# A change to a kernel

A Trainium2 kernel in raw Bass. Each change is traced through the code before it is run; then its result is given, and at the end why.

## The inputs

From the reference program:

~~~python
D_MODEL = 1024
BATCH = 1
SEQ = 512
DEPTH = 1
D_MIX = D_MODEL
M_HEADS = 4
M_HEAD_DIM = 128
D_MLSTM = M_HEADS * M_HEAD_DIM
D_GMLP = D_MIX - D_MLSTM
G_GROUPS = 4
G_DIM = D_GMLP // G_GROUPS
CHUNK = 128
CONV_K = 4
N_EXPERTS = 32
TOP_K = 4
D_FF = D_MODEL
SWIGLU_LIMIT = 7.0
SWIGLU_ALPHA = 1.702
MOE_BLOCK = 128
EPS = 1e-6
PROJ_SIZES = (D_MLSTM, D_MLSTM, D_MLSTM, D_MLSTM, M_HEADS, M_HEADS, D_GMLP, D_GMLP)
D_PROJ = sum(PROJ_SIZES)
kernel_name = "hybrid_mlstm_gmlp_moe"
_drawn_inputs = setup_inputs
def setup_inputs(seed: int = 0) -> dict:
    key = jax.random.key(seed)
    ks = jax.random.split(key, 24)
    nrm = lambda k, shape, s: jax.random.normal(k, shape, jnp.float32) * s
    L = DEPTH
    return {
        "x": nrm(ks[0], (BATCH, SEQ, D_MODEL), 1.0),
        "norm1_gain": 1.0 + nrm(ks[1], (L, D_MODEL), 0.05),
        "w_in": nrm(ks[2], (L, D_MODEL, D_PROJ), D_MODEL ** -0.5),
        "conv_qk": nrm(ks[3], (L, CONV_K, 2 * D_MLSTM), CONV_K ** -0.5),
        "b_igate": nrm(ks[4], (L, M_HEADS), 0.1),
        "b_fgate": jnp.linspace(3.0, 6.0, M_HEADS, dtype=jnp.float32)[None] + nrm(ks[5], (L, M_HEADS), 0.1),
        "mlstm_norm_gain": 1.0 + nrm(ks[6], (L, M_HEADS, M_HEAD_DIM), 0.05),
        "gmlp_ln_gain": 1.0 + nrm(ks[7], (L, D_GMLP), 0.05),
        "w_spatial": nrm(ks[8], (L, G_GROUPS, CHUNK, CHUNK), CHUNK ** -0.5),
        "b_spatial": 1.0 + nrm(ks[9], (L, G_GROUPS, CHUNK), 0.1),
        "gmlp_out_gain": 1.0 + nrm(ks[10], (L, D_GMLP), 0.05),
        "w_out": nrm(ks[11], (L, D_MIX, D_MODEL), D_MIX ** -0.5),
        "norm2_gain": 1.0 + nrm(ks[12], (L, D_MODEL), 0.05),
        "w_router": nrm(ks[13], (L, D_MODEL, N_EXPERTS), D_MODEL ** -0.5),
        "b_router": nrm(ks[14], (L, N_EXPERTS), 0.01),
        "w_up": nrm(ks[15], (L, N_EXPERTS, D_MODEL, 2 * D_FF), D_MODEL ** -0.5),
        "b_up": nrm(ks[16], (L, N_EXPERTS, 2 * D_FF), 0.02),
        "w_down": nrm(ks[17], (L, N_EXPERTS, D_FF, D_MODEL), D_FF ** -0.5),
        "b_down": nrm(ks[18], (L, N_EXPERTS, D_MODEL), 0.02),
        "final_gain": 1.0 + nrm(ks[19], (D_MODEL,), 0.05),
    }
def setup_inputs(seed=0):
    import zlib
    import numpy as np
    out = dict(_drawn_inputs(seed))
    spreads = {}
    factors = {'b_igate': 64.0, 'b_up': 6.246, 'b_down': 7.218}
    for name, (base, spread) in spreads.items():
        noise = np.random.default_rng([zlib.crc32(name.encode()), seed]).standard_normal(out[name].shape)
        drawn = base * np.exp(spread * noise) if base else spread * noise
        out[name] = __import__('jax').numpy.asarray(drawn.astype(out[name].dtype))
    for name, factor in factors.items():
        out[name] = (out[name] * factor).astype(out[name].dtype)
    return out
~~~

## The kernel

This version passes the check below. Parts that the changes do not touch are left out, as marked.

~~~python
import concourse.bass as bass
from concourse import mybir
from contextlib import ExitStack
f32 = mybir.dt.float32
f16 = mybir.dt.float16
i32 = mybir.dt.int32
u32 = mybir.dt.uint32
ALU = mybir.AluOpType
ACT = mybir.ActivationFunctionType
AXX = mybir.AxisListType.X
P = 128
T = 512
D = 1024
NT = T // P
NK = D // P
H = 4
HD = 128
DH = H * HD
NE = 32
TOPK = 4
BT = 32
NBMAX = T * TOPK // BT + NE
NROW = (T + BT) * H
YROW = (T * TOPK + BT) * H
QC = D // H
# ... lines 26 to 29 left out
def hybrid_layer(nc, x, norm1_gain, w_in, conv_qk, b_igate, b_fgate, mlstm_norm_gain, gmlp_ln_gain,
# ... lines 31 to 33 left out
    with ctx:
        def sb(name, shape, dt=f32):
            return ctx.enter_context(nc.sbuf_tensor(name, shape, dt))
        def sem(name):
            return ctx.enter_context(nc.semaphore(name))
        def sems(name, n):
            return [sem(f"{name}{i}") for i in range(n)]
# ... lines 41 to 44 left out
        W = [sb("W0", [P, WSZ]), sb("W1", [P, WSZ])]
# ... lines 46 to 53 left out
        idx_tab = sb("idx_tab", [P, NBMAX], u32)
        gate_tab = sb("gate_tab", [P, NBMAX + 1])
        order_tab = sb("order_tab", [P, NE], i32)
        base_tab = sb("base_tab", [P, NE + 3], i32)
        idx_g = sb("idx_g", [P, 1], u32)
        idx_s = sb("idx_s", [P, 1], u32)
        half = sb("half", [P, H])
        misc = sb("misc", [P, 3624])
# ... lines 62 to 65 left out
        xg, xT, ysb = m(QC), m(QC), m(QC)
# ... lines 67 to 86 left out
        st = m(64)
        R = W[1]
        xnT = R[:, 0:4096].rearrange("p (k t) -> p k t", k=NK)
        HT = R[:, 0:2048].rearrange("p (b k t) -> p b k t", b=2, k=NK)
        HS = R[:, 2048:4096].rearrange("p (b n) -> p b n", b=2)
        qkpre = R[:, 4096:8216].rearrange("p (f t) -> p f t", f=8)
        WT = R[:, 4096:6144].rearrange("p (c n) -> p c n", c=NT)
        kw = R[:, 6144:7680].rearrange("p (c n) -> p c n", c=3)
        logits = misc[:, 1024:1152].rearrange("p (c n) -> p c n", c=NT)
        qkT = R[:, 8216:12312].rearrange("p (f t) -> p f t", f=8)
        osig = R[:, 12312:14360].rearrange("p (c n) -> p c n", c=NT)
        sigtmp = R[:, 12312:13336].rearrange("p (b n) -> p b n", b=2)
        ug = R[:, 14360:16408].rearrange("p (c n) -> p c n", c=NT)
        vg = R[:, 16408:18456].rearrange("p (c n) -> p c n", c=NT)
        G = R[:, 18456:24576]
# ... lines 102 to 108 left out
        n2row = G[:, 0:1024]
# ... lines 110 to 120 left out
        S = W[0][:, 2 * UPH:3 * UPH]
        xres = S[:, 0:4096].rearrange("p (c n) -> p c n", c=NT)
        hcat = S[:, 4096:8192].rearrange("p (c n) -> p c n", c=NT)
        vsqj = G[:, 2056:2568]
        sq1k = misc[:, 0:1024]
# ... lines 126 to 131 left out
        def r(n):
            off[0] += n
            return R[:, off[0] - n:off[0]]
# ... lines 135 to 142 left out
        Mk = r(128).rearrange("p (c e) -> p c e", c=NT)
        pos = r(128).rearrange("p (c e) -> p c e", c=NT)
        iota_i = r(96).bitcast(i32)
        iota_f = r(96)
        tokm_i = r(16).bitcast(i32)
        tokm = r(16)
        part_i = r(4).bitcast(i32)
        partf = r(4)
# ... lines 151 to 159 left out
        before = r(36)
# ... lines 161 to 163 left out
        Mk16 = r(64).bitcast(f16).rearrange("p (c e) -> p c e", c=NT)
        ones16, stri16 = r(64).bitcast(f16), r(64).bitcast(f16)
        iota16 = r(48).bitcast(f16)
        lo16, hi16 = r(8).bitcast(f16), r(8).bitcast(f16)
        U16 = r(256).bitcast(f16).rearrange("p (a t) -> p a t", a=16)
        UT16 = r(256).bitcast(f16).rearrange("p (a t) -> p a t", a=16)
        G16 = r(768).bitcast(f16).rearrange("p (a g) -> p a g", a=16)
        Ug = r(512).rearrange("p (a t) -> p a t", a=16)
# ... lines 172 to 178 stand in the diff
        assert off[0] <= 14336
        B = [ctx.enter_context(nc.psum_tensor(f"B{i}", [P, 512], f32)) for i in range(8)]
        s_tile = sems("s_tile", NT)
        s_late_e, s_before, s_place, s_atp, s_order = (sem("s_late_e"), sem("s_before"), sem("s_place"), sem("s_atp"),
                                                       sem("s_order"))
        s_gb, s_gtab, s_small_tab, s_spread, s_g32 = (sem("s_gb"), sem("s_gtab"), sem("s_small_tab"), sem("s_spread"),
                                                      sem("s_g32"))
        s_rows, s_wg, s_small, s_late = sem("s_rows"), sem("s_wg"), sem("s_small"), sem("s_late")
        s_grp = sems("s_grp", 6)
        s_wo, s_xres = sem("s_wo"), sem("s_xres")
        s_const = sem("s_const")
        s_xsq, s_xs, s_xT, s_xTe = sem("s_xsq"), sem("s_xs"), sem("s_xT"), sem("s_xTe")
        s_rT, s_rTe = sem("s_rT"), sem("s_rTe")
        s_gates, s_gneg, s_gln, s_lf = sem("s_gates"), sem("s_gneg"), sem("s_gln"), sem("s_lf")
        s_btok, s_rtok, s_rbT, s_q, s_tq, s_tqe = (sem("s_btok"), sem("s_rtok"), sem("s_rbT"), sem("s_q"),
                                                  sem("s_tq"), sem("s_tqe"))
        s_proj, s_pev = sem("s_proj"), sem("s_pev")
        s_conv, s_sig, s_qk = sem("s_conv"), sem("s_sig"), sem("s_qk")
        s_vnm, s_vsq, s_vh = sem("s_vnm"), sem("s_vsq"), sem("s_vh")
        s_wspT, s_wspe, s_wspm = sem("s_wspT"), sem("s_wspe"), sem("s_wspm")
        s_sp, s_hg, s_hsq, s_hgr = sem("s_sp"), sem("s_hg"), sem("s_hsq"), sem("s_hgr")
        s_nm, s_s, s_k = sem("s_nm"), sem("s_s"), sem("s_k")
        s_at, s_e, s_wt, s_kw = sem("s_at"), sem("s_e"), sem("s_wt"), sem("s_kw")
        s_p, s_nd = sem("s_p"), sem("s_nd")
        s_xc, s_lsq, s_hm = sem("s_xc"), sem("s_lsq"), sem("s_hm")
        s_hT, s_hTe, s_out, s_h, s_h2, s_hs = (sem("s_hT"), sem("s_hTe"), sem("s_out"), sem("s_h"), sem("s_h2"),
                                              sem("s_hs"))
        s_nT, s_nTe, s_lg, s_lge = sem("s_nT"), sem("s_nTe"), sem("s_lg"), sem("s_lge")
        s_rowst = sems("s_rowst", NT)
        s_trash = sem("s_trash")
        s_rc, s_v8, s_ex = sem("s_rc"), sem("s_v8"), sem("s_ex")
        s_mk, s_cnt, s_nbb, s_bb, s_ug, s_tabs, s_tab = (sem("s_mk"), sem("s_cnt"), sem("s_nbb"), sem("s_bb"),
# ... lines 211 to 216 stand in the diff
        m_u = sems("m_u", 4)
        m_z, m_gl, m_sg, m_lc, m_t, m_act, m_aT = (sem(n) for n in ("m_z", "m_gl", "m_sg", "m_lc", "m_t", "m_act",
                                                                   "m_aT"))
        m_yh = sem("m_yh")
        m_y, m_yb, m_ys, m_sc, m_is, m_ig = sem("m_y"), sem("m_yb"), sem("m_ys"), sem("m_sc"), sem("m_is"), sem("m_ig")
        f_sq, f_out, f_sum = sem("f_sq"), sem("f_out"), sem("f_sum")
        f_ready, f_y, f_r = sem("f_ready"), sem("f_y"), sem("f_r")
        s_xr, s_vr, s_hsr, s_lr, s_hr = sem("s_xr"), sem("s_vr"), sem("s_hsr"), sem("s_lr"), sem("s_hr")
        ch = {n: sem(f"chain_{n}") for n in ("dve", "pool", "act")}
        def chained(eng, name):
            n = [0]
            def link(ins):
                n[0] += 1
                ins.then_inc(ch[name], 1)
                eng.wait_ge(ch[name], n[0])
# ... lines 232 to 242 left out
        def load_bias_up(eng, par, e):
            src = b_up[0, e].rearrange("e (a j c) -> (e j) a c", j=H, c=128)
            eng.dma_start(bias_up[par][0:P:BT, :].rearrange("p (a c) -> p a c", c=128), src).then_inc(s_bu[par], 16)
        def load_bias_dn(eng, par, e):
            src = b_down[0, e].rearrange("e (j c) -> (e j) c", j=H)
            eng.dma_start(bias_dn[par][0:P:BT, :], src).then_inc(s_bd[par], 16)
        block = ctx.enter_context(nc.Block())
        @block.sync
        def _(sp):
# ... lines 252 to 264 left out
            sp.dma_start(n2row, norm2_gain.broadcast_to([P, D])).then_inc(s_n2row, 16)
            sp.wait_ge(s_proj, 24)
            for c in range(NT):
                sp.dma_start(xres[:, c, :], x[0, P * c:P * (c + 1), :]).then_inc(s_xres, 16)
# ... lines 269 to 276 left out
            for c in range(NT):
# ... lines 278 to 287 left out
                sp.wait_ge(s_hs, c + 1)
                rows = slice(P * H * c, P * H * (c + 1))
                sp.dma_start(hres[rows, :].rearrange("(p j) n -> p (j n)", j=H), xres[:, c, :]).then_inc(s_rowst[c], 16)
                sp.dma_start(hsrow[rows, :].rearrange("(p j) n -> p (j n)", j=H), HS[:, c % 2, :])\
                    .then_inc(s_rowst[c], 16)
# ... lines 293 to 295 left out
            for c in range(NT):
                sp.wait_ge(s_rowst[c], 32)
# ... lines 298 to 300 left out
            sp.wait_ge(s_gtab, 1)
# ... lines 302 to 304 left out
            with sp.Fori(1, NE // 2) as i:
                for par in range(2):
                    e = bass.ts(sp.value_load(order_tab[0:1, bass.ts(2 * i + par, 1)], min_val=0, max_val=NE - 1), 1)
# ... lines 308 to 322 left out
            done = sp.value_load(base_tab[0:1, NE - 1:NE], min_val=1, max_val=NBMAX - 1)
            sp.wait_ge(m_y, done)
            sp.nop(nofuse=True)
            sp.dma_start(grow, final_gain.rearrange("(a n) -> a n", a=1).broadcast_to([P, D]))\
# ... lines 327 to 340 left out
        def _(pool):
# ... lines 342 to 355 left out
            def rstd(col, n, done):
                link(pool.tensor_scalar(col, col, 1.0 / n, EPS, ALU.mult, ALU.add))
                pool.tensor_tensor(col, col, half[:, 0:col.shape[1]], ALU.pow).then_inc(done, 1)
            for c in range(NT):
                pool.wait_ge(s_xsq, c + 1)
                rstd(st[:, c:c + 1], D, s_xr)
# ... lines 362 to 365 left out
            def heads(c):
                pool.wait_ge(s_lsq, H * (c + 1))
                rstd(st[:, 24:28], HD, s_lr)
            def gate_in(c):
                pool.wait_ge(s_vsq, c + 1)
                rstd(st[:, 16 + c:17 + c], DH, s_vr)
            def gate_out(c):
                pool.wait_ge(s_hsq, c + 1)
                rstd(st[:, 20 + c:21 + c], DH, s_hsr)
# ... lines 375 to 380 left out
            pool.memset(misc[:, BIAS0:BIAS0 + 2 * (512 + QC)], 0.0).then_inc(s_bz, 1)
            pool.iota(iota_i, pattern=[[1, NBMAX]], base=0, channel_multiplier=0).then_inc(s_rc, 1)
            pool.iota(tokm_i, pattern=[[TOPK * P, NT], [1, TOPK]], base=-TOPK * T, channel_multiplier=TOPK)\
# ... lines 384 to 386 left out
            pool.memset(ones16, 1.0).then_inc(s_rc, 1)
# ... lines 388 to 395 left out
            for c in range(NT):
                pool.wait_ge(s_h2, c + 1)
                rstd(st[:, 40 + c:41 + c], D, s_hr)
            pool.wait_ge(s_rc, 8)
            for buf in (hres, hsrow):
                pool.dma_start(buf[T * H:NROW, :], zrow).then_inc(s_trash, 16)
# ... lines 402 to 411 stand in the diff
                                        in_offset=bass.IndirectOffsetOnAxis(ap=idx_g[:, 0:1], axis=0))\
                    .then_inc(m_xg, 16)
            def scatter(g):
                pool.tensor_copy(idx_s[:], idx_y[:, bass.ts(g, 1)]).then_inc(m_is, 1)
                pool.wait_ge(m_is, g + 1)
                pool.wait_ge(m_ys, g + 1)
                pool.nop(nofuse=True)
# ... lines 419 to 424 stand in the diff
            gather(2)
            pool.wait_ge(m_xT, 3)
            gather(3)
            pool.wait_ge(s_ytab, 1)
            scatter(0)
            with pool.Fori(4, total + 1) as g:
                pool.wait_ge(m_xT, g)
# ... lines 432 to 436 left out
            for back in (2, 1):
                g = pool.value_load(base_tab[0:1, NE + back:NE + back + 1], min_val=NE - back, max_val=NBMAX - 1 - back)
# ... lines 439 to 441 left out
            pool.wait_ge(m_sc, 16 * total)
            pool.nop(nofuse=True)
            pool.wait_ge(m_xg, 16 * total + 16)
# ... lines 445 to 450 left out
        def _(act):
            link = chained(act, "act")
            act.dma_start(wg, w_in[0, :, 2048:2056].rearrange("(k p) n -> p k n", p=P)).then_inc(s_wg, 16)
            act.dma_start(bg[:, 0:4], b_igate.broadcast_to([P, H])).then_inc(s_gb, 16)
            act.dma_start(bg[:, 4:8], b_fgate.broadcast_to([P, H])).then_inc(s_gb, 16)
            for c in range(NT):
                act.wait_ge(s_tile[c], 16)
                act.activation(qkT[:, 2 * c:2 * c + 2, :], xin[:, c, :].rearrange("p (a n) -> p a n", a=2), ACT.Square,
                               accum_out=st[:, c:c + 1]).then_inc(s_xsq, 1)
            act.dma_start(lng, gmlp_ln_gain.broadcast_to([P, DH])).then_inc(s_small, 16)
            act.dma_start(rb, b_router.broadcast_to([P, NE])).then_inc(s_small, 16)
# ... lines 462 to 466 left out
            for n in range(8):
                act.wait_ge(s_proj, n + 1)
                act.activation(qkpre[:, n, 3:515], B[n % 2][:], ACT.Copy).then_inc(s_pev, 1)
# ... lines 470 to 478 left out
            for c in range(NT):
                act.wait_ge(s_proj, 9 + c)
                act.activation(vaug[:, c, :, 0:HD], B[c % 2][:].rearrange("p (h d) -> p h d", h=H), ACT.Copy)\
# ... lines 482 to 489 left out
            def gelu_vg(c):
                act.wait_ge(s_proj, 17 + 2 * c)
                act.activation(vg[:, c, :], B[0][:], ACT.Gelu_apprx_tanh, accum_out=st[:, 8 + c:9 + c])\
# ... lines 493 to 500 left out
            def squares_vg(c):
                act.wait_ge(s_vnm, c + 1)
                after_squares()
                act.activation(vsqj, vg[:, c, :], ACT.Square, bias=st[:, 12 + c:13 + c],
                               accum_out=st[:, 16 + c:17 + c]).then_inc(s_vsq, 1)
                squares[0] = (s_vsq, c + 1)
            def squares_gating(c):
                act.wait_ge(s_hg, c + 1)
                after_squares()
                act.activation(vsqj, hcat[:, c, DH:D], ACT.Square, accum_out=st[:, 20 + c:21 + c]).then_inc(s_hsq, 1)
                squares[0] = (s_hsq, c + 1)
            def exps(c):
                act.wait_ge(s_at, c + 1)
                act.activation(AT[:, c % 2, :], AT[:, c % 2, :], ACT.Exp).then_inc(s_e, 1)
                if c < NT - 1:
                    act.wait_ge(s_k, c + 1)
                    for h in range(H):
                        act.activation(kw[:, c, HD * h:HD * (h + 1)], B[4][:, HD * h:HD * (h + 1)], ACT.Copy,
                                       scale=tq[:, 1, c, h:h + 1]).then_inc(s_kw, 1)
            def squares_heads(c):
                act.wait_ge(s_xc, c + 1)
                after_squares()
                for h in range(H):
                    act.activation(vsqj[:, HD * h:HD * (h + 1)], hcat[:, c, HD * h:HD * (h + 1)], ACT.Square,
                                   accum_out=st[:, 24 + h:25 + h]).then_inc(s_lsq, 1)
                squares[0] = (s_lsq, H * (c + 1))
            def squares_h(c):
                act.wait_ge(s_h, 2 * (c + 1))
# ... lines 529 to 534 stand in the diff
            for step, c in ((gelu_vg, 0), (squares_heads, 0), (squares_vg, 0), (gelu_u, 0), (squares_heads, 1),
                            (gelu_vg, 1), (squares_heads, 2), (squares_vg, 1), (gelu_u, 1), (squares_heads, 3),
                            (gelu_vg, 2), (squares_vg, 2), (squares_gating, 0), (gelu_u, 2), (squares_gating, 1),
                            (gelu_vg, 3), (squares_vg, 3), (squares_gating, 2), (gelu_u, 3), (squares_gating, 3),
                            (squares_h, 0), (squares_h, 1), (squares_h, 2), (squares_h, 3)):
# ... lines 540 to 542 left out
            act.wait_ge(s_ug, 1)
            act.activation(G32, G16, ACT.Copy).then_inc(s_g32, 1)
            act.wait_ge(s_tab, 1)
            total = act.value_load(base_tab[0:1, NE:NE + 1], min_val=NE, max_val=NBMAX - 1)
            with act.Fori(0, total) as g:
                act.wait_ge(m_gl, g + 1)
                act.activation(sg, z[:, 0:256], ACT.Sigmoid, scale=ALPHA).then_inc(m_sg, 1)
# ... lines 550 to 555 left out
        def _(dve):
# ... lines 557 to 560 left out
            def x_norm(c):
                dve.wait_ge(s_xr, c + 1)
                V.tensor_scalar(xin[:, c, :], xin[:, c, :], st[:, c:c + 1], None, ALU.mult).then_inc(s_xs, 1)
            x_norm(0)
            for c in range(NT):
# ... lines 566 to 572 left out
                for hf in range(2):
                    i = 2 * c + hf
                    dve.wait_ge(s_xT, i + 1)
                    V.tensor_tensor(xnT[:, 4 * hf:4 * hf + 4, P * c:P * (c + 1)],
                                    B[6 + hf][:].rearrange("p (k t) -> p k t", k=4),
                                    rowsT[:, 4 * hf:4 * hf + 4].unsqueeze(2).broadcast_to([P, 4, P]), ALU.mult)\
# ... lines 579 to 581 left out
            link(V.tensor_tensor(gf, B[4][:, 0:32].rearrange("p (c n) -> p c n", c=NT),
                                 bg.unsqueeze(1).broadcast_to([P, NT, 8]), ALU.add))
            link(V.tensor_scalar(gtmp, gf[:, :, 4:8], -1.0, None, ALU.mult))
# ... lines 585 to 588 left out
            def conv(f):
                dve.wait_ge(s_pev, f + 1)
                for j in range(4):
                    w = rowsT[:, 24 + 8 * j + f:25 + 8 * j + f]
                    if j == 0:
                        ins = V.tensor_scalar(qkT[:, f, :], qkpre[:, f, 0:T], w, None, ALU.mult)
                    else:
                        ins = V.scalar_tensor_tensor(qkT[:, f, :], qkpre[:, f, j:j + T], w, qkT[:, f, :],
                                                     ALU.mult, ALU.add)
# ... lines 598 to 600 left out
            def silu(f):
                dve.wait_ge(s_sig, f + 1)
                V.scalar_tensor_tensor(qkT[:, f, :], qkT[:, f, :], 1.0 if f < 4 else HD ** -0.5,
                                       sigtmp[:, f % 2, :], ALU.mult, ALU.mult).then_inc(s_qk, 1)
            def gates_rows():
# ... lines 606 to 617 left out
                for c in range(NT):
                    link(V.tensor_tensor(Ml[:, c:c + 1], mp[:, c:c + 1], cm[a][:, c, 191:192], ALU.max))
                    link(V.tensor_tensor(mp[:, c + 1:c + 2], Ml[:, c:c + 1], bT[:, c, P - 1:P], ALU.add))
                mpb = mp[:, 0:NT].unsqueeze(2).broadcast_to([H, NT, P])
                Mlb = Ml[:, :].unsqueeze(2).broadcast_to([H, NT, P])
                link(V.tensor_tensor(negM, cm[a][:, :, 64:192], mpb, ALU.max))
                link(V.tensor_scalar(negM, negM, -1.0, None, ALU.mult))
# ... lines 625 to 643 left out
            def vg_mean(c):
                dve.wait_ge(s_pev, 17 + 2 * c)
                V.tensor_scalar(st[:, 12 + c:13 + c], st[:, 8 + c:9 + c], -1.0 / DH, None, ALU.mult).then_inc(s_vnm, 1)
            def vg_norm(c):
                dve.wait_ge(s_vr, c + 1)
                link(V.tensor_scalar(vg[:, c, :], vg[:, c, :], st[:, 12 + c:13 + c], st[:, 16 + c:17 + c],
                                     ALU.add, ALU.mult))
                V.tensor_tensor(vg[:, c, :], vg[:, c, :], lng, ALU.mult).then_inc(s_vh, 1)
            def gating(c):
                dve.wait_ge(s_sp, c + 1)
                dve.wait_ge(s_pev, 18 + 2 * c)
                for g in range(H):
                    ins = V.scalar_tensor_tensor(hcat[:, c, DH + P * g:DH + P * (g + 1)], B[7][:, P * g:P * (g + 1)],
                                                 rowsT[:, 56 + g:57 + g], ug[:, c, P * g:P * (g + 1)], ALU.add, ALU.mult)
                ins.then_inc(s_hg, 1)
            def gating_norm(c):
                dve.wait_ge(s_hsr, c + 1)
                V.tensor_scalar(hcat[:, c, DH:D], hcat[:, c, DH:D], st[:, 20 + c:21 + c], None, ALU.mult)\
                    .then_inc(s_hgr, 1)
            def exponents(c):
# ... lines 664 to 666 left out
                for h in range(H):
                    ins = V.scalar_tensor_tensor(AT[:, c % 2, P * h:P * (h + 1)], B[2][:, P * h:P * (h + 1)],
                                                 rtok[:, H * c + h:H * c + h + 1], maskneg, ALU.add, ALU.add)
                ins.then_inc(s_at, 1)
            def weights(c):
                dve.wait_ge(s_e, c + 1)
                dve.wait_ge(s_s, c + 1)
                V.tensor_tensor(WT[:, c, :], AT[:, c % 2, :], B[3][:], ALU.mult).then_inc(s_wt, 1)
            def numerators(c):
                if c >= 1:
                    dve.wait_ge(s_hm, c)
                for h in range(H):
# ... lines 679 to 683 left out
                    else:
                        if c < NT - 1:
                            V.scalar_tensor_tensor(Cst[:, h, :], Cst[:, h, :], tq[:, 2, c, h:h + 1], b[:, 258:387],
                                                   ALU.mult, ALU.add)
                        link(V.tensor_scalar(ND[:, h, :], b[:, 129:258], tq[:, 0, c, h:h + 1], None, ALU.mult))
                        V.tensor_tensor(ND[:, h, :], ND[:, h, :], b[:, 0:129], ALU.add).then_inc(s_nd, 1)
                dve.wait_ge(s_nd, H * (c + 1))
            def heads_norm(c):
                den, neg = st[:, 28:32], st[:, 32:36]
                hc = hcat[:, c, 0:DH].rearrange("p (h d) -> p h d", h=H)
                link(V.scalar_tensor_tensor(den, ND[:, :, HD], -1.0, ND[:, :, HD], ALU.mult, ALU.max))
                link(V.tensor_tensor(den, den, tq[:, 3, c, :], ALU.max))
                link(V.reciprocal(den, den))
                link(V.tensor_tensor(hc, ND[:, :, 0:HD], den.unsqueeze(2).broadcast_to([P, H, HD]), ALU.mult))
                link(V.tensor_reduce(neg, hc, AXX, ALU.add))
                link(V.tensor_scalar(neg, neg, -1.0 / HD, None, ALU.mult))
                V.tensor_tensor(hc, hc, neg.unsqueeze(2).broadcast_to([P, H, HD]), ALU.add).then_inc(s_xc, 1)
                dve.wait_ge(s_xc, c + 1)
            def heads_gate(c):
                dve.wait_ge(s_lr, c + 1)
                for h in range(H):
                    s = slice(HD * h, HD * (h + 1))
                    ins = V.scalar_tensor_tensor(hcat[:, c, s], hcat[:, c, s], st[:, 24 + h:25 + h], osig[:, c, s],
                                                 ALU.mult, ALU.mult)
                ins.then_inc(s_hm, 1)
            def cat_evac(c):
                for hf in range(2):
                    dve.wait_ge(s_hT, 2 * c + hf + 1)
                    V.tensor_tensor(HT[:, c % 2, 4 * hf:4 * hf + 4, :], B[2 + hf][:].rearrange("p (k t) -> p k t", k=4),
                                    rowsT[:, 8 + 4 * hf:12 + 4 * hf].unsqueeze(2).broadcast_to([P, 4, P]), ALU.mult)\
                        .then_inc(s_hTe, 1)
            def residual(c, n):
                dve.wait_ge(s_out, 2 * c + n + 1)
                if c == 0 and n == 0:
# ... lines 718 to 738 stand in the diff
                    V.tensor_tensor(hnT[:, c % 2, 4 * hf:4 * hf + 4, :], B[4 + hf][:].rearrange("p (k t) -> p k t", k=4),
                                    n2g[:, 4 * hf:4 * hf + 4].unsqueeze(2).broadcast_to([P, 4, P]), ALU.mult)\
                        .then_inc(s_nTe, 1)
            def top_experts(c):
                dve.wait_ge(s_lg, c + 1)
                dve.wait_ge(s_hr, c + 1)
                V.scalar_tensor_tensor(logits[:, c, :], B[6][:, 0:NE], st[:, 40 + c:41 + c], rb, ALU.mult, ALU.add)\
# ... lines 746 to 750 left out
                link(V.tensor_tensor(OH[:, c], iota_f[:, 0:NE].unsqueeze(1).broadcast_to([P, TOPK, NE]),
                                     idxf[:, c, :].unsqueeze(2).broadcast_to([P, TOPK, NE]), ALU.is_equal))
                link(V.tensor_reduce(Mk[:, c, :], OH[:, c].rearrange("p k e -> p e k"), AXX, ALU.add))
                V.tensor_copy(Mk16[:, c, :], Mk[:, c, :]).then_inc(s_mk, 1)
# ... lines 755 to 766 left out
                step(c)
            for c in range(NT):
                residual(c, 0)
                if c + 1 < NT:
                    cat_evac(c + 1)
# ... lines 772 to 781 stand in the diff
                    V.tensor_copy(iota16, iota_i)
                    V.tensor_copy(tokm, tokm_i)
                    V.tensor_copy(spread16, ident[0:BT, 0:BT].unsqueeze(1).broadcast_to([BT, H, BT]))
                    V.tensor_copy(spread, ident[0:BT, 0:BT].unsqueeze(1).broadcast_to([BT, H, BT]))
                    V.tensor_scalar(part_i[:, 1:2], part_i[:, 0:1], 5, None, ALU.logical_shift_right)
                    link(V.tensor_scalar(part_i[:, 2:3], part_i[:, 0:1], 31, None, ALU.bitwise_and))
                    link(V.tensor_copy(partf[:, 1:3], part_i[:, 1:3]))
                    link(V.tensor_scalar(partf[:, 3:4], partf[:, 1:2], float(T * TOPK * H), None, ALU.add))
                    V.tensor_scalar(partf[:, 2:3], partf[:, 2:3], float(H), None, ALU.mult)
# ... lines 791 to 806 stand in the diff
            V.tensor_scalar(before[0:NE, 0:NE], before[0:NE, 0:NE], 0.0, 1.0, ALU.max, ALU.min).then_inc(s_before, 1)
            dve.wait_ge(s_bb, 1)
            link(V.tensor_copy(bbs[:, 0:NE], B[1][:, 0:NE]))
            link(V.scalar_tensor_tensor(pos, bbs[:, 0:NE].unsqueeze(1).broadcast_to([P, NT, NE]), float(BT),
                                        B[2][:, 0:128].rearrange("p (c e) -> p c e", c=NT), ALU.mult, ALU.add))
            link(V.tensor_tensor(OHD, OH, pos.unsqueeze(2).broadcast_to([P, NT, TOPK, NE]), ALU.mult))
            link(V.tensor_reduce(dest, OHD, AXX, ALU.add))
# ... lines 814 to 820 left out
            slots = iota16[:, 0:BT].unsqueeze(1).broadcast_to([P, 16, BT])
            blocks = iota16.unsqueeze(1).broadcast_to([P, 16, NBMAX])
            lo_b, hi_b = lo16.unsqueeze(2).broadcast_to([P, 16, BT]), hi16.unsqueeze(2).broadcast_to([P, 16, NBMAX])
            link(V.tensor_tensor(U16, slots, lo_b, ALU.is_equal))
            V.tensor_tensor(UT16, U16, tokm.unsqueeze(2).broadcast_to([P, NT * TOPK, BT]), ALU.mult)
            V.tensor_tensor(G16, blocks, hi_b, ALU.is_equal).then_inc(s_ug, 1)
            dve.wait_ge(s_place, 1)
# ... lines 828 to 833 stand in the diff
            V.tensor_copy(base_tab[:, 0:NE + 1], B[7][:, 0:NE + 1])
            V.tensor_scalar(base_tab[:, NE + 1:NE + 2], B[7][:, NE:NE + 1], -1.0, None, ALU.add)
            V.tensor_scalar(base_tab[:, NE + 2:NE + 3], B[7][:, NE:NE + 1], -2.0, None, ALU.add)
            link(V.tensor_copy(order_tab[:], B[7][:, 64:64 + NE]))
            dve.wait_ge(s_spread, 1)
            V.tensor_scalar(rowf, B[4][:, 0:NBMAX], 0.0, partf[:, 2:3], ALU.is_equal, ALU.mult)
            link(V.tensor_scalar(tok_i, B[4][:, 0:NBMAX], float(T * TOPK), None, ALU.add))
            link(V.tensor_scalar(tok_i, tok_i, 2, 2, ALU.logical_shift_right, ALU.logical_shift_left))
            V.scalar_tensor_tensor(idx_tab[:], tok_i, partf[:, 1:2], rowf, ALU.add, ALU.add).then_inc(s_tab, 1)
            link(V.tensor_scalar(rowf, rowf, partf[:, 3:4], None, ALU.add))
            V.scalar_tensor_tensor(idx_y, B[4][:, 0:NBMAX], float(H), rowf, ALU.mult, ALU.add).then_inc(s_ytab, 1)
            dve.wait_ge(s_ex, 1)
            link(V.tensor_reduce(gsum, gate, AXX, ALU.add))
            link(V.reciprocal(grec, gsum))
# ... lines 848 to 858 stand in the diff
                    dve.wait_ge(m_aT, g)
                dve.wait_ge(m_u[3], g + 1)
                V.tensor_tensor(z, B[0][:], bias_up[par], ALU.add).then_inc(m_z, 1)
                dve.wait_ge(m_z, g + 1)
                V.tensor_scalar(glu, glu, LIMIT, None, ALU.min).then_inc(m_gl, 1)
                V.tensor_scalar(lin, lin, LIMIT, -LIMIT, ALU.min, ALU.max).then_inc(m_lc, 1)
                dve.wait_ge(m_lc, g + 1)
                V.scalar_tensor_tensor(lin, lin, 1.0, glu, ALU.add, ALU.mult).then_inc(m_t, 1)
                dve.wait_ge(m_t, g + 1)
                dve.wait_ge(m_sg, g + 1)
                V.tensor_tensor(glu.rearrange("p (m r i) -> p m i r", m=2, r=4),
                                lin.rearrange("p (m i r) -> p m i r", m=2, r=4),
                                sg.rearrange("p (m i r) -> p m i r", m=2, r=4), ALU.mult).then_inc(m_act, 1)
                x_turn(g + 1)
            def block_out(g, par):
                dve.wait_ge(m_y, g)
                dve.wait_ge(m_is, g)
                V.tensor_tensor(ysb, B[5][:, 0:QC], bias_dn[par], ALU.add).then_inc(m_yb, 1)
                dve.wait_ge(m_yb, g + 1)
                V.tensor_scalar(ysb, ysb, gate_tab[:, bass.ts(g, 1)], None, ALU.mult).then_inc(m_ys, 1)
# ... lines 879 to 881 left out
                dve.wait_ge(m_act, g + 1)
                V.transpose(aT, z[:, 0:256]).then_inc(m_aT, 1)
            def x_turn(g):
                dve.wait_ge(m_xg, 16 * g + 16)
# ... lines 886 to 893 stand in the diff
                V.stream_shuffle(bias_up[par], bias_up[par], [0] * BT).then_inc(s_buc, 1)
                dve.wait_ge(s_buc, 2 * i + (par + 1))
                dve.nop(nofuse=True)
                lead = not isinstance(first, int)
                block_front(first, par, lead)
# ... lines 899 to 904 stand in the diff
                dve.wait_ge(s_bdc, 2 * i + (par + 1))
                dve.nop(nofuse=True)
                with dve.If_lt(dve.to_reg(first + 1), dve.to_reg(last)):
                    with dve.Fori(first + 1, last) as g:
# ... lines 909 to 911 left out
            def base(e):
                return dve.value_load(base_tab[0:1, bass.ts(e, 1)], min_val=1, max_val=NBMAX - 1)
# ... lines 914 to 918 left out
            block_out(dve.value_load(base_tab[0:1, NE:NE + 1], min_val=NE, max_val=NBMAX - 1), 1)
            def sums(c):
                dve.wait_ge(s_tile[c], 48)
                part = [yfin[:, c, D * k:D * (k + 1)] for k in range(TOPK)]
                link(V.tensor_tensor(yfin[:, c, 0:2 * D], yfin[:, c, 0:2 * D], yfin[:, c, 2 * D:4 * D], ALU.add))
                link(V.tensor_tensor(part[0], part[0], part[1], ALU.add))
                V.tensor_tensor(hfin[:, c, :], hfin[:, c, :], part[0], ALU.add).then_inc(f_sum, 1)
            def final_norm(c):
                dve.wait_ge(f_r, c + 1)
                V.scalar_tensor_tensor(hfin[:, c, :], hfin[:, c, :], st_f[:, c:c + 1], grow, ALU.mult, ALU.mult)\
# ... lines 929 to 936 left out
        def _(pe):
            mm = nc.tensor.matmul
            def project(n, lhs, rhs, slot):
# ... lines 940 to 942 left out
                for k in range(NK):
                    ins = mm(B[n % 2][:], lhs(k), rhs(k), start=(k == 0), stop=(k == NK - 1))
# ... lines 945 to 961 left out
            for c in range(NT):
                for k in range(NK):
                    ins = mm(B[4][:, 8 * c:8 * (c + 1)], xnT[:, k, P * c:P * (c + 1)], wg[:, k, :],
                             start=(k == 0), stop=(k == NK - 1))
            ins.then_inc(s_gates, 1)
            for f in range(8):
                slot, col = (QG, KG)[f // 4], 128 * (f % 4)
                project(f, lambda k: grp[slot][:, k, col:col + 128], lambda k: xnT[:, k, :], slot)
                if f == 1:
                    pe.wait_ge(s_lf, 1)
                    pe.wait_ge(s_const, 4)
                    mm(B[5][:, 0:16], tri, lf, start=True, stop=True).then_inc(s_btok, 1)
                if f == 3:
                    pe.wait_ge(s_rtok, 1)
                    for c in range(NT):
                        mm(B[5][0:H, P * c:P * (c + 1)], rtok[:, H * c:H * (c + 1)], ident[:], start=True, stop=True)
                        ins = mm(B[4][0:H, P * c:P * (c + 1)], lf[:, H * c:H * (c + 1)], tri, start=True, stop=True)
# ... lines 979 to 982 left out
            for q in range(4):
                for c in range(NT):
                    o = 16 * q + 4 * c
                    ins = mm(B[5][:, o:o + 4], Q[:, q, c, :], ident[0:H, 0:H], start=True, stop=True)
# ... lines 987 to 998 left out
            def chunk_products(c):
# ... lines 1000 to 1007 left out
                for h in range(H):
                    ins = mm(B[3][:, P * h:P * (h + 1)], qkT[:, H + h, t], qkT[:, h, t], start=True, stop=True)
# ... lines 1010 to 1015 left out
            def chunk_heads(c):
# ... lines 1017 to 1019 left out
                for h in range(H):
# ... lines 1021 to 1024 left out
                    ins = mm(b[:, 0:129], WT[:, c, P * h:P * (h + 1)], vaug[:, c, h, :], start=True, stop=True)
                    if c >= 1:
                        ins = mm(b[:, 129:258], qkT[:, h, P * c:P * (c + 1)], Cst[:, h, :], start=True, stop=True)
                    if c < NT - 1:
                        ins = mm(b[:, 258:387], kw[:, c, HD * h:HD * (h + 1)], vaug[:, c, h, :], start=True, stop=True)
# ... lines 1030 to 1040 left out
            def project_out(c):
                pe.wait_ge(s_hTe, 2 * c + 2)
                for n in range(2):
                    if c >= 1:
                        pe.wait_ge(s_h, 2 * (c - 1) + n + 1)
                    for k in range(NK):
                        ins = mm(B[n][:], HT[:, c % 2, k, :], wo[:, k, 512 * n:512 * (n + 1)],
# ... lines 1048 to 1053 left out
            def router(c):
                if c >= 1:
                    pe.wait_ge(s_nTe, 2 * c)
                for hf in range(2):
                    pe.wait_ge(s_h, 2 * c + hf + 1)
                    for k in range(4):
                        ins = nc.tensor.transpose(B[4 + hf][:, P * k:P * (k + 1)],
                                                  xres[:, c, P * (4 * hf + k):P * (4 * hf + k + 1)], ident[:])
# ... lines 1062 to 1064 left out
                for k in range(NK):
                    if k % 4 == 0:
                        pe.wait_ge(s_nTe, 2 * c + k // 4 + 1)
                    ins = mm(B[6][:, 0:NE], hnT[:, c % 2, k, :], wr[:, k, :], start=(k == 0), stop=(k == NK - 1))
# ... lines 1069 to 1092 left out
            pe.wait_ge(s_mk, NT)
            for c in range(NT):
                mm(B[0][0:NE, 0:1], Mk16[:, c, :], ones16[:, 0:1], start=(c == 0), stop=(c == NT - 1))
            for c in range(NT):
                for d in range(c + 1):
# ... lines 1098 to 1103 stand in the diff
            mm(B[1][:, 0:NE], nbb[0:NE, 0:P], before[0:NE, 0:NE], start=True, stop=True).then_inc(s_bb, 1)
            mm(B[6][0:NE, 0:1], before[0:NE, 0:NE], ones[0:NE, 0:1], start=True, stop=True).then_inc(s_place, 1)
            def table(U, G, bank):
                for a in range(NT * TOPK):
                    ins = mm(B[bank][0:BT, 0:NBMAX], U[:, a, :], G[:, a, :], start=(a == 0), stop=(a == NT * TOPK - 1))
                ins.then_inc(s_tabs, 1)
            def spread_table(n, sp, small, bank):
                pe.wait_ge(s_small_tab, n)
                mm(B[bank][:, 0:NBMAX], sp.rearrange("p j t -> p (j t)"), small, start=True, stop=True)\
                    .then_inc(s_spread, 1)
            pe.wait_ge(s_ug, 1)
            table(UT16, G16, 3)
            pe.wait_ge(s_atp, 1)
# ... lines 1117 to 1126 stand in the diff
                    pe.wait_ge(m_z, g)
                for k in range(NK):
                    if loaded is not None and k % 2 == 0:
                        pe.wait_ge(s_w[par][k // 2], loaded)
                        pe.nop(nofuse=True)
                    for j in range(H):
                        ins = mm(B[0][BT * j:BT * (j + 1), :].rearrange("p (g h c) -> p g h c", g=2, h=2),
                                 xT[:, BT * k:BT * (k + 1)], up(par)[:, k, :, :, P * j:P * (j + 1)],
# ... lines 1135 to 1137 left out
            def block_down(g, par, loaded):
                pe.wait_ge(m_aT, g)
                pe.wait_ge(m_yb, g)
                for q in range(NK):
# ... lines 1142 to 1144 left out
                    for j in range(H):
                        ins = mm(B[5][BT * j:BT * (j + 1), 0:QC], aT[:, BT * q:BT * (q + 1)],
                                 down(par)[:, q, QC * j:QC * (j + 1)], start=(q == 0), stop=(q == NK - 1))
                    if q % 4 == 3:
                        ins.then_inc(m_yh if q == 3 else m_y, 1)
            def expert(par, i, first, last):
                lead = not isinstance(first, int)
# ... lines 1152 to 1157 stand in the diff
                        block_down(g, par, 16 * i + 16)
            def base(e):
                return pe.value_load(base_tab[0:1, bass.ts(e, 1)], min_val=1, max_val=NBMAX - 1)
            pe.wait_ge(s_tab, 1)
            expert(0, 0, 0, base(1))
# ... lines 1163 to 1166 left out
            total = pe.value_load(base_tab[0:1, NE:NE + 1], min_val=NE, max_val=NBMAX - 1)
            block_down(total, 1, 16 * (NE // 2))
# ... lines 1169 to 1171 left out
_OUTS = [((1, T, D), "float32")]
# ... lines 1173 to 1189 left out
~~~

## The check

Each version is built for the chip and then run in the instruction-level simulator with its race detector on. The run must end, and the outputs must be finite and agree with the reference within bounds. A version can fail by a data race, a semaphore race, a deadlock, NaN or inf, wrong values, a read of memory that it has not written, or a refusal by the build. The simulator fills memory that was never written with NaN and refuses most reads of bytes that still belong to an earlier tile.

## Change 1, to the kernel above

~~~diff
--- before.py
+++ after.py
@@ -172,7 +172,11 @@
         tok_s, gate_s = r(48).bitcast(f16)[0:BT, :], r(96)[0:BT, :]
         spread16 = r(64).bitcast(f16)[0:BT, :].rearrange("p (j t) -> p j t", j=H)
         spread = r(128)[0:BT, :].rearrange("p (j t) -> p j t", j=H)
-        G32 = misc[:, QC:QC + 1536].rearrange("p (a g) -> p a g", a=16)
+        G32 = R[:, 14360:15896].rearrange("p (a g) -> p a g", a=16)
+        rk0 = r(4)
+        F0 = r(128).rearrange("p (c t) -> p c t", c=NT)
+        F16 = r(256).bitcast(f16).rearrange("p (c j t) -> p c j t", c=NT, j=H)
+        trash0 = r(4)
         rowf = r(96)
         tok_i = r(96).bitcast(i32)
         zrow = r(256)
@@ -211,6 +215,7 @@
                                                                 sem("s_ug"), sem("s_tabs"), sem("s_tab"))
         s_w = [sems(f"s_w{par}_", 6) for par in range(2)]
         s_n2row, s_ytab = sem("s_n2row"), sem("s_ytab")
+        s_hpre, s_f16, s_fidx = sem("s_hpre"), sem("s_f16"), sem("s_fidx")
         s_bu, s_bd = sems("s_bu", 2), sems("s_bd", 2)
         s_bz, s_buc, s_bdc = sem("s_bz"), sem("s_buc"), sem("s_bdc")
         m_xg, m_xT = sem("m_xg"), sem("m_xT")
@@ -402,10 +407,9 @@
             for c in range(NT):
                 pool.wait_ge(s_rowst[c], 32)
             pool.wait_ge(s_trash, 32)
-            pool.wait_ge(s_tab, 1)
-            total = pool.value_load(base_tab[0:1, NE:NE + 1], min_val=NE, max_val=NBMAX - 1)
             def gather(g):
-                pool.tensor_copy(idx_g[:], idx_tab[:, bass.ts(g, 1)]).then_inc(m_ig, 1)
+                if not isinstance(g, int) or g > 0:
+                    pool.tensor_copy(idx_g[:], idx_tab[:, bass.ts(g, 1)]).then_inc(m_ig, 1)
                 pool.wait_ge(m_ig, g + 1)
                 pool.nop(nofuse=True)
                 pool.indirect_dma_start(out=xg, out_offset=None, in_=hsrow,
@@ -419,6 +423,8 @@
                 pool.indirect_dma_start(out=yrow, out_offset=bass.IndirectOffsetOnAxis(ap=idx_s[:, 0:1], axis=0),
                                         in_=ysb, in_offset=None).then_inc(m_sc, 16)
             gather(0)
+            pool.wait_ge(s_tab, 1)
+            total = pool.value_load(base_tab[0:1, NE:NE + 1], min_val=NE, max_val=NBMAX - 1)
             pool.wait_ge(m_xT, 1)
             gather(1)
             pool.wait_ge(m_xT, 2)
@@ -529,6 +535,9 @@
                 if c >= 1:
                     act.wait_ge(s_h2, c)
                 act.activation(sq1k, xres[:, c, :], ACT.Square, accum_out=st[:, 40 + c:41 + c]).then_inc(s_h2, 1)
+                act.wait_ge(s_hr, c + 1)
+                act.wait_ge(s_hpre, 2 * c + 2)
+                act.activation(HS[:, c % 2, :], HS[:, c % 2, :], ACT.Copy, scale=st[:, 40 + c:41 + c]).then_inc(s_hs, 1)
             for c in range(NT):
                 sigmoid_o(c)
                 exps(c)
@@ -718,21 +727,20 @@
                     dve.wait_ge(s_xres, 16 * NT)
                 s = slice(512 * n, 512 * (n + 1))
                 V.tensor_tensor(xres[:, c, s], B[n][:], xres[:, c, s], ALU.add).then_inc(s_h, 1)
-            def by_row(row, m, r):
-                return row.rearrange("p (m j i r) -> p m r j i", m=4, j=H, r=2)[:, m, r]
-            def by_group(row, m, r):
-                return row.rearrange("p (j m r i) -> p m r j i", j=H, m=4, r=2)[:, m, r]
-            def second_norm(c):
-                dve.wait_ge(s_hr, c + 1)
-                if c >= 2:
-                    dve.wait_ge(s_rowst[c - 2], 32)
-                if c == 0:
-                    dve.wait_ge(s_n2row, 16)
-                for m in range(4):
-                    for r in range(2):
-                        ins = V.scalar_tensor_tensor(by_group(HS[:, c % 2, :], m, r), by_row(xres[:, c, :], m, r),
-                                                     st[:, 40 + c:41 + c], by_row(n2row, m, r), ALU.mult, ALU.mult)
-                ins.then_inc(s_hs, 1)
+            def by_row(row, m):
+                return row.rearrange("p (m j i r) -> p m r j i", m=4, j=H, r=2)[:, m]
+            def by_group(row, m):
+                return row.rearrange("p (j m r i) -> p m r j i", j=H, m=4, r=2)[:, m]
+            def second_gain(c, n):
+                if n == 0:
+                    if c >= 2:
+                        dve.wait_ge(s_rowst[c - 2], 32)
+                    if c == 0:
+                        dve.wait_ge(s_n2row, 16)
+                dve.wait_ge(s_h, 2 * c + n + 1)
+                for m in (2 * n, 2 * n + 1):
+                    ins = V.tensor_tensor(by_group(HS[:, c % 2, :], m), by_row(xres[:, c, :], m), by_row(n2row, m), ALU.mult)
+                ins.then_inc(s_hpre, 1)
             def norm_evac(c):
                 for hf in range(2):
                     dve.wait_ge(s_nT, 2 * c + hf + 1)
@@ -772,10 +780,11 @@
                 if c >= 1:
                     norm_evac(c - 1)
                     top_experts(c - 1)
+                second_gain(c, 0)
                 residual(c, 1)
                 if c == NT - 1:
                     norm_evac(c)
-                second_norm(c)
+                second_gain(c, 1)
                 if c == 0:
                     dve.wait_ge(s_rc, 8)
                     V.tensor_copy(iota_f, iota_i)
@@ -791,16 +800,28 @@
                     link(V.tensor_copy(partf[:, 0:1], part_i[:, 0:1]))
                     V.tensor_scalar(late[:, 1:2], partf[:, 0:1], 1.5, None, ALU.is_gt)
                     link(V.tensor_scalar(expb, ones, partf[:, 0:1], None, ALU.mult))
+                    link(V.tensor_scalar(partf[:, 0:1], partf[:, 1:2], float(T * H), None, ALU.add))
             top_experts(NT - 1)
             V.tensor_tensor(gate, v8[:, :, 0:TOPK], v8[:, :, 0:1].broadcast_to([P, NT, TOPK]), ALU.subtract)\
                 .then_inc(s_v8, 1)
             dve.wait_ge(s_cnt, 1)
+            ranks0 = B[2][:, 0:NT * NE].rearrange("p (c e) -> p c e", c=NT)[:, :, 0]
+            link(V.scalar_tensor_tensor(rk0, ranks0, 1.0, Mk[:, :, 0], ALU.add, ALU.mult))
+            link(V.tensor_tensor(F0, iota_f[:, 1:BT + 1].unsqueeze(1).broadcast_to([P, NT, BT]),
+                                 rk0.unsqueeze(2).broadcast_to([P, NT, BT]), ALU.is_equal))
+            V.tensor_tensor(F16, F0.unsqueeze(2).broadcast_to([P, NT, H, BT]),
+                            tokm.rearrange("p (c k) -> p c k", c=NT)[:, :, 0:1].unsqueeze(3)
+                            .broadcast_to([P, NT, H, BT]), ALU.mult).then_inc(s_f16, 1)
             link(V.tensor_scalar(cnt_i[0:NE, 1:2], B[0][0:NE, 0:1], float(BT - 1), None, ALU.add))
             link(V.tensor_scalar(cnt_i[0:NE, 2:3], cnt_i[0:NE, 1:2], 5, None, ALU.logical_shift_right))
             link(V.tensor_scalar(cnt[0:NE, 4:5], cnt_i[0:NE, 2:3], 1.0, None, ALU.max))
             link(V.tensor_scalar(late[0:NE, 0:1], cnt[0:NE, 4:5], 1.0, late[0:NE, 1:2], ALU.is_equal, ALU.mult))
             V.tensor_scalar(nbb[0:NE, P:P + NE], ones[0:NE, 0:NE], late[0:NE, 0:1], None, ALU.mult).then_inc(s_nbb, 1)
             link(V.tensor_scalar(nbb[0:NE, 0:P], ones[0:NE, :], cnt[0:NE, 4:5], None, ALU.mult))
+            dve.wait_ge(s_fidx, 1)
+            link(V.tensor_scalar(trash0[:, 0:1], B[7][:, 0:1], 0.0, partf[:, 2:3], ALU.is_equal, ALU.mult))
+            V.scalar_tensor_tensor(idx_g[:], B[7][:, 0:1], partf[:, 0:1], trash0[:, 0:1], ALU.add, ALU.add)\
+                .then_inc(m_ig, 1)
             dve.wait_ge(s_late_e, 1)
             link(V.scalar_tensor_tensor(before[0:NE, 0:NE], B[5][0:NE, 0:NE], late[0:NE, 0:1], tre[0:NE, 0:NE],
                                         ALU.subtract, ALU.add))
@@ -828,6 +849,8 @@
             link(V.tensor_copy(late[0:NE, 2:3], B[6][0:NE, 0:1]))
             V.tensor_scalar(behind[0:NE, 0:NE + 1], iota_f[0:NE, 0:NE + 1], late[0:NE, 2:3], None, ALU.is_gt)
             V.tensor_scalar(atp[0:NE, 0:NE], iota_f[0:NE, 0:NE], late[0:NE, 2:3], None, ALU.is_equal).then_inc(s_atp, 1)
+            dve.wait_ge(m_xg, 16)
+            V.transpose(xT, xg).then_inc(m_xT, 1)
             dve.wait_ge(s_tabs, 1)
             V.tensor_copy(tok_s, B[3][0:BT, 0:NBMAX]).then_inc(s_small_tab, 1)
             dve.wait_ge(s_order, 1)
@@ -848,11 +871,12 @@
             link(V.tensor_tensor(gate, gate, grec.unsqueeze(2).broadcast_to([P, NT, TOPK]), ALU.mult))
             V.tensor_tensor(Ug.rearrange("p (c k) t -> p c k t", c=NT), U16.rearrange("p (c k) t -> p c k t", c=NT),
                             gate.unsqueeze(3).broadcast_to([P, NT, TOPK, BT]), ALU.mult).then_inc(s_ug, 1)
-            dve.wait_ge(s_tabs, 2)
-            V.tensor_copy(gate_s, B[7][0:BT, 0:NBMAX]).then_inc(s_small_tab, 1)
-            dve.wait_ge(s_spread, 2)
-            V.tensor_copy(gate_tab[:, 1:NBMAX + 1], B[6][:, 0:NBMAX]).then_inc(s_gtab, 1)
-            dve.wait_ge(s_gtab, 1)
+            def gates_done():
+                dve.wait_ge(s_tabs, 2)
+                V.tensor_copy(gate_s, B[7][0:BT, 0:NBMAX]).then_inc(s_small_tab, 1)
+                dve.wait_ge(s_spread, 2)
+                V.tensor_copy(gate_tab[:, 1:NBMAX + 1], B[6][:, 0:NBMAX]).then_inc(s_gtab, 1)
+                dve.wait_ge(s_gtab, 1)
             def block_front(g, par, lead):
                 glu, lin = z[:, 0:256], z[:, 256:512]
                 if lead:
@@ -886,8 +910,6 @@
                 V.transpose(xT, xg).then_inc(m_xT, 1)
             V.memset(ysb, 0.0).then_inc(m_yb, 1)
             dve.wait_ge(m_yb, 1)
-            dve.wait_ge(s_tab, 1)
-            x_turn(0)
             def expert(par, i, first, last):
                 dve.wait_ge(s_bu[par], 16 * i + 16)
                 dve.nop(nofuse=True)
@@ -899,6 +921,8 @@
                 act_turn(first, lead)
                 if lead:
                     block_out(first, 1 - par)
+                else:
+                    gates_done()
                 dve.wait_ge(s_bd[par], 16 * i + 16)
                 dve.nop(nofuse=True)
                 V.stream_shuffle(bias_dn[par], bias_dn[par], [0] * BT).then_inc(s_bdc, 1)
@@ -1098,6 +1122,11 @@
                     ins = mm(B[2][:, NE * c:NE * (c + 1)], stri16 if d == c else ones16, Mk16[:, d, :],
                              start=(d == 0), stop=(d == c))
             ins.then_inc(s_cnt, 1)
+            pe.wait_ge(s_f16, 1)
+            for c in range(NT):
+                ins = mm(B[7][:, 0:1], F16[:, c].rearrange("p j t -> p (j t)"), ones16[:, 0:1],
+                         start=(c == 0), stop=(c == NT - 1))
+            ins.then_inc(s_fidx, 1)
             pe.wait_ge(s_nbb, 1)
             mm(B[5][0:NE, 0:NE], nbb[0:NE, P:P + NE], ident[0:NE, 0:NE], start=True, stop=True).then_inc(s_late_e, 1)
             pe.wait_ge(s_before, 1)
@@ -1117,10 +1146,11 @@
             mm(B[7][:, 0:NE + 1], nbb[0:NE, 0:P], behind[0:NE, 0:NE + 1], start=True, stop=True)
             mm(B[7][:, 64:64 + NE], expb[0:NE, :], atp[0:NE, 0:NE], start=True, stop=True).then_inc(s_order, 1)
             spread_table(1, spread16, tok_s, 4)
-            pe.wait_ge(s_ug, 2)
-            pe.wait_ge(s_g32, 1)
-            table(Ug, G32, 7)
-            spread_table(2, spread, gate_s, 6)
+            def gates():
+                pe.wait_ge(s_ug, 2)
+                pe.wait_ge(s_g32, 1)
+                table(Ug, G32, 7)
+                spread_table(2, spread, gate_s, 6)
             def block_up(g, par, before, loaded):
                 pe.wait_ge(m_xT, g + 1)
                 if before:
@@ -1152,6 +1182,8 @@
                 block_up(first, par, lead, 16 * i + 16)
                 if lead:
                     block_down(first, 1 - par, 16 * i + 16 * par)
+                else:
+                    gates()
                 with pe.If_lt(pe.to_reg(first + 1), pe.to_reg(last)):
                     with pe.Fori(first + 1, last) as g:
                         block_up(g, par, True, None)
~~~

### Trace

1. Hunks in order.
- G32 moves from `misc[:, QC:QC + 1536]` to `R[:, 14360:15896]`. New r() buffers are rk0 (4), F0 (128), F16 (256) and trash0 (4), placed before rowf, tok_i and zrow.
- New semaphores: s_hpre, s_f16, s_fidx.
- Pool: gather(0) no longer copies idx_g, and now stands before the s_tab wait and the read of total.
- ACT squares_h: in-place scaling of HS, which increments s_hs.
- DVE: second_norm becomes second_gain(c, n), which writes HS in halves and increments s_hpre. It is called before and after residual(c, 1).
- DVE: partf[:,0:1] is rewritten. rk0, F0 and F16 come after s_cnt; trash0 and idx_g come after s_fidx.
- DVE: the first transpose of xg moves ahead of the s_tabs wait; gates_done moves into expert 0; the s_tab wait and x_turn(0) go.
- PE: F16 matmuls into B[7][:,0:1]. The gate table and its spread go behind block_up(0).

2. Space. r() grows by 4+128+256+4 = 392 words under `assert off[0] <= 14336`. The starting offset and several allocations are left out, so the total cannot be formed. The printed ones come to 3748 words with the new ones, which does not point to an overflow. Three more semaphores stay under the 256 on the core, of which some are reserved, by the printed list.

3. G32. Words 14360..15896 lie inside ug (14360:16408) and above every r() buffer. DVE last reads ug in gating(3). ACT writes G32 after `act.wait_ge(s_ug, 1)`, and DVE increments s_ug far later in its queue, so the order holds. PE reads G32 after s_g32. The other risk is the load of weights into W[1], where up block k=7 covers 14336:16384. SP has `sp.wait_ge(s_gtab, 1)` before its three unseen lines and the Fori. s_gtab now comes after the PE table and the B[6] copy, so a load behind that wait is safe. Whether an earlier unseen line fills this part of W[1] is not printed. Each up chunk takes a pair of k and one count of 16, so chunk 3 would start at 12288, where r() buffers may lie too; a load of k=7 alone would not fit that count.

4. second_gain indices. by_row(row, m) gives [P, r, j, i] with steps 1, 64, 2; by_group gives steps 32, 256, 1. For n=0, m is 0 and 1, columns 0..511 of xres, which is exactly residual(c,0)'s half. `dve.wait_ge(s_h, 2 * c + n + 1)` is 1 for (0,0), 2 for (0,1), 8 for (3,1): each is met by the matching residual. Three free dimensions also occur in the OHD product on the same instruction. The product x*gain followed by *rstd is the old value up to rounding.

5. HS reuse. c=0 writes slot 0 after s_h reaches 1, hence after s_out from PE, which has finished reading xnT in its queue. At c=2, does slot 0 still belong to the store? `dve.wait_ge(s_rowst[c - 2], 32)` covers both DMAs of chunk 0. ACT waits s_hr c+1 and `s_hpre >= 2 * c + 2`: 2, 4, 6, 8 against two increments per chunk. SP stores after s_hs c+1, now incremented by ACT. xres is complete too, since ACT waited s_h 2(c+1).

6. A cycle in that loop? DVE at (2,0) needs s_rowst[0], which needs s_hs 1, then ACT with s_hr 1 and s_hpre 2, both reached in c=0. s_hr c+1 needs s_h2 c+1, which ACT increments just before its wait. No cycle. The ACT Copy with an AP scale is the form exps already uses, fp32 in SBUF.

7. partf[:,0:1]. It holds p; late[:,1:2] and expb read it, and expb is linked. Then it becomes j + 2048, with T*H = 2048. Every later printed use is the new index. Lines 814 to 820 are unseen.

8. Index arithmetic. B[2][:, c, 0] is the zero-based rank for expert 0, as pos uses it. rk0 = (rank+1)*Mk, so a token outside expert 0 gives 0 and matches none of 1..32. Rank 0 matches t=0, rank 31 matches t=31. tokm at k=0 is 4*token - 2048; multiples of 4 down to -2048 are exact in fp16. PE sums into partition 32j+t. A filled slot gives 4*token + j. An empty slot gives 0, so trash0 = 4t and the index is 2048 + 4t + j, at most 2175, below NROW = 2176. A real token never gives 0, since 4*511 - 2048 = -4. This equals idx_tab column 0 if position 0 is expert 0: late needs p > 1.5, so experts 0 and 1 are never moved back, and block 0 is expert 0's.

9. Writers before readers. tokm, iota_f and partf were written in the c=0 branch, with linked instructions after them. rk0 and F0 are linked before use. F16 increments s_f16; PE waits it; s_fidx guards B[7]. Each DVE instruction has at most one PSUM input. `.then_inc(m_ig, 1)` orders idx_g before the Pool DMA.

10. B[7]. Is there a bank conflict? After the F16 matmuls, PE next writes B[7] only behind s_atp, incremented by a later DVE instruction. DVE reads B[7] after s_fidx while PE works on B[5]. Separate in time and bank. Between PE's s_f16 wait and s_nbb no cycle exists: DVE issues F16 before either.

11. m_ig and m_xT. m_ig: DVE brings 1, and Pool's copy for gather(1) brings 2, issued after m_xT 1. So the wait at 1 can be met by DVE alone, and idx_g is not overwritten during DMA 0, whose completion the transpose requires through `dve.wait_ge(m_xg, 16)`. m_xT still gets one increment per block: the inline transpose replaces x_turn(0).

12. xg and xT memory. xg, xT and ysb are carved from misc. If they start at 0, sq1k overlaps them; ACT's last sq1k write precedes s_hs 4, and Pool waits all s_rowst before gather(0). G32 no longer lies on xT. The DRAM rows are ready by s_rowst 32 and s_trash 32.

13. zrow moves up 392 words, perhaps into osig. Its writer and its guard are in left-out lines, so nothing is claimed.

14. Postponed gates. PE: block_up(0) needs m_xT 1 and s_w[0], then gates waits s_ug 2, s_g32 and table 2. DVE: block_front(0) needs m_u[3], m_sg and x_turn(1). Pool gives gather(1) after s_tab and m_xT 1; ACT reaches its loop after s_tab. DVE then runs gates_done, with s_tabs 2 and s_spread 2 supplied by PE without any further DVE step. PE blocks next on block_up(1)'s waits only after gates. No cycle among these.

15. SP is the remaining party: s_gtab now depends on block 0's front, hence on s_w[0] and s_bu[0] for expert 0. If those loads stood behind `sp.wait_ge(s_gtab, 1)`, the machine would stop. The Fori starts at i=1, and W[0] does not hold the tables, so expert 0's loads have no printed cause to stand there; three unseen lines follow the wait, where expert 1 fits. s_bd[0] is waited after gates_done, so it is safe either way.

16. Removed `dve.wait_ge(s_tab, 1)`: DVE itself wrote base_tab, and the linked order_tab copy follows it. gate_tab is first read in block_out(1), column 1, after gates_done. B[6] and B[7] were last read by DVE ahead of s_ug 2.

17. Weighing. No fault stands in the printed lines. The riskiest new access is gather(0) through a DVE-written idx_g, closed by `pool.wait_ge(m_ig, g + 1)` and by the m_xT 1 wait before reuse. The residual risks are the unseen placement of expert 0's loads against s_gtab, and the shift of the r() buffers. The forecast is that the version passes.

Verdict before the run: it passes the check (chance of passing: 77 in 100).

### Result

The version passed the check. It also gave the right result on a Trainium2 chip.

## Why change 1 passed

A near version failed with a data race:

~~~text
RaceCondition: Single-core race (core 0)
READ(W0) without proper synchronization with prior op WRITE(W0) which is DVE instruction #227, but this READ is only synchronized with DVE instructions through #224.
Prior Instruction I-1278 : DVE TensorTensor wait:S[s_xres]>=64 out=[dt.float32@W0_set+16384:[[24576, 128], [1, 512]]] in=[dt.float32@B0_set:[[512, 128], [1, 512]], dt.float32@W0_set+16384:[[24576, 128], [1, 512]]] op=AluOpType.add  update:S[s_h]++1
[cut]
~~~

From that version to this one:

~~~diff
--- before.py
+++ after.py
@@ -738,4 +738,5 @@
                     if c == 0:
                         dve.wait_ge(s_n2row, 16)
+                dve.wait_ge(s_h, 2 * c + n + 1)
                 for m in (2 * n, 2 * n + 1):
                     ins = V.tensor_tensor(by_group(HS[:, c % 2, :], m), by_row(xres[:, c, :], m), by_row(n2row, m), ALU.mult)
~~~

The easiest place to break is the new early read of `xres`. The unchanged `residual(c, n)` writes half a row of `xres`, and `second_gain` reads that half on the same engine. `dve.wait_ge(s_h, 2 * c + n + 1)` keeps it right: 1 at (0, 0), 2 at (0, 1), 8 at (3, 1), each the increment of the residual that wrote the half.

The near version differs only by that line. Its message names I-1278, DVE instruction #227, as the writer: a TensorTensor add with `S[s_xres]>=64`, 512 columns of W0 and `update:S[s_h]++1`. That is `residual(0, 0)`. The read is known only to be ordered through #224. The reader is cut off; it is likely the first product of `second_gain(0, 0)`.

The rule is on the Vector engine page of the Trainium skill: queue order and the DRAIN do not make a same-engine read-after-write safe. The message applies the same rule. In the kernel before the change, `second_norm` waited on `s_hr`, which follows `s_h2`, which ACT gives after `act.wait_ge(s_h, 2 * (c + 1))`, so both halves were covered through that chain. The near version was not run on a chip; this version gave the right result there.

The trace in hindsight. The forecast was right. Step 4 quotes the deciding wait and checks that its values are met, but treats it as index matching and never says that the read would race without it; step 17 ranks the `idx_g` path as riskiest instead.

Step 14 is false in "s_tabs 2 and s_spread 2 supplied by PE without any further DVE step": `spread_table(2, ...)` waits `s_small_tab` 2, which DVE gives inside `gates_done` after `s_tabs` 2. The chain still ends.

Steps 2, 3, 12, 13 and 15 rested on left-out lines or guesses, step 8 partly on them for block order. The pass settles the space total, the `zrow` shift and the placement of expert 0's loads against `s_gtab`.

To carry over. When a DVE read of a buffer is moved forward to just behind its DVE writer, find which wait on another engine's semaphore used to cover the write, and check that a wait that covers the writer, such as one on its own increment, or an explicit drain replaces it.
